# RWKV-7 head stage: level-1 inverse on the PE, state carry accumulated in PSUM, a flat step score, and a later drain of the weight parts

A Trainium2 kernel in Tile, reviewed for correctness before it was run.

## The reference

~~~python
import jax, jax.numpy as jnp
from jax import lax
import numpy as np
D_MODEL = 1024
BATCH = 1
SEQ = 256
DEPTH = 2
D_FF = 2816
NORM_EPS = 1e-5
CONV_W = 3
HEAD_SIZE = 64
N_HEADS = D_MODEL // HEAD_SIZE
D_DECAY_LORA = 64
D_AAA_LORA = 64
D_MV_LORA = 32
D_GATE_LORA = 160
GN_EPS = 64e-5
N_MIX = 6
N_CONV = (DEPTH + 1) // 2
N_RWKV = DEPTH // 2
N_VRES = max(N_RWKV - 1, 0)
kernel_name = "hybrid_shortconv_rwkv7_macaron"
def rms_norm(x, g):
    xf = x.astype(jnp.float32)
    y = xf * lax.rsqrt(jnp.mean(xf * xf, axis=-1, keepdims=True) + NORM_EPS)
    return (y * g.astype(jnp.float32)).astype(x.dtype)
def swiglu(x, w_gu, w_d):
    gate, up = jnp.split(x @ w_gu, 2, axis=-1)
    return (jax.nn.silu(gate) * up) @ w_d
def short_conv_mixer(x, w_in, conv_w, w_out):
    gb, gc, h = jnp.split(x @ w_in, 3, axis=-1)
    z = gc * h
    z = lax.conv_general_dilated(
        z, conv_w[:, None, :].astype(z.dtype), window_strides=(1,),
        padding=[(CONV_W - 1, 0)], dimension_numbers=('NWC', 'WIO', 'NWC'),
        feature_group_count=D_MODEL)
    return (gb * z) @ w_out
def wkv7_scan(r, w, k, v, a, b):
    tm = lambda t: jnp.moveaxis(t.astype(jnp.float32), 1, 0)
    def step(S, inp):
        r_t, w_t, k_t, v_t, a_t, b_t = inp
        sa = jnp.einsum('bhij,bhj->bhi', S, a_t)
        S = S * w_t[:, :, None, :] + sa[..., None] * b_t[:, :, None, :] + v_t[..., None] * k_t[:, :, None, :]
        y = jnp.einsum('bhij,bhj->bhi', S, r_t)
        return S, y
    B, _, H, N = r.shape
    S0 = jnp.zeros((B, H, N, N), jnp.float32)
    _, y = lax.scan(step, S0, (tm(r), tm(w), tm(k), tm(v), tm(a), tm(b)))
    return jnp.moveaxis(y, 0, 1)
def rwkv7_mixer(x, v_first, mu, w_rkv, w0, w1, w2, a0, a1, a2, g1, g2,
                k_k, k_a, r_k, ln_w, ln_b, w_o, v_res):
    B, S, D = x.shape
    H, N = N_HEADS, HEAD_SIZE
    xx = jnp.pad(x, ((0, 0), (1, 0), (0, 0)))[:, :-1] - x
    xs = x[None] + xx[None] * mu[:, None, None, :]
    r, k, v = jnp.einsum('pbsd,pde->pbse', xs[:3], w_rkv)
    xw, xa, xg = xs[3], xs[4], xs[5]
    w_log = -jax.nn.softplus(-(w0 + jnp.tanh(xw @ w1) @ w2).astype(jnp.float32)) - 0.5
    decay = jnp.exp(-jnp.exp(w_log))
    a = jax.nn.sigmoid(a0 + (xa @ a1) @ a2)
    g = jax.nn.sigmoid(xg @ g1) @ g2
    kk = (k * k_k).reshape(B, S, H, N).astype(jnp.float32)
    kk = kk / jnp.maximum(jnp.linalg.norm(kk, axis=-1, keepdims=True), 1e-12)
    k = k * (1 + (a - 1) * k_a)
    if v_res is None:
        v_first = v
    else:
        v0, v1, v2 = v_res
        v = v + (v_first - v) * jax.nn.sigmoid(v0 + (xs[2] @ v1) @ v2)
    rh, kh, vh = (t.reshape(B, S, H, N) for t in (r, k, v))
    ah = a.reshape(B, S, H, N).astype(jnp.float32)
    y = wkv7_scan(rh, decay.reshape(B, S, H, N), kh, vh, -kk, kk * ah)
    mean = jnp.mean(y, axis=-1, keepdims=True)
    var = jnp.mean(jnp.square(y - mean), axis=-1, keepdims=True)
    y = ((y - mean) * lax.rsqrt(var + GN_EPS)).reshape(B, S, D)
    y = y * ln_w.astype(jnp.float32) + ln_b.astype(jnp.float32)
    bonus = jnp.sum(rh.astype(jnp.float32) * kh.astype(jnp.float32) * r_k.astype(jnp.float32),
                    axis=-1, keepdims=True) * vh.astype(jnp.float32)
    y = (y + bonus.reshape(B, S, D)).astype(x.dtype)
    return (y * g) @ w_o, v_first
def setup_inputs(seed: int = 0) -> dict:
    key = jax.random.key(seed)
    ks = iter(jax.random.split(key, 40))
    nrm = lambda shape, scale: jax.random.normal(next(ks), shape, jnp.float32) * scale
    uni = lambda shape, lo, hi: jax.random.uniform(next(ks), shape, jnp.float32, lo, hi)
    D, F, H, N = D_MODEL, D_FF, N_HEADS, HEAD_SIZE
    R = N_RWKV
    return {
        "x": nrm((BATCH, SEQ, D), 1.0),
        "norm_g": 1.0 + nrm((DEPTH, 3, D), 0.02),
        "final_g": 1.0 + nrm((D,), 0.02),
        "ffn_w_gu": nrm((DEPTH, 2, D, 2 * F), D ** -0.5),
        "ffn_w_d": nrm((DEPTH, 2, F, D), F ** -0.5),
        "conv_w_in": nrm((N_CONV, D, 3 * D), D ** -0.5),
        "conv_w": nrm((N_CONV, CONV_W, D), CONV_W ** -0.5),
        "conv_w_out": nrm((N_CONV, D, D), D ** -0.5),
        "rwkv_mu": uni((R, N_MIX, D), 0.0, 1.0),
        "rwkv_w_rkv": nrm((R, 3, D, D), D ** -0.5),
        "rwkv_w0": uni((R, D), -5.0, 1.0),
        "rwkv_w1": nrm((R, D, D_DECAY_LORA), D ** -0.5),
        "rwkv_w2": nrm((R, D_DECAY_LORA, D), 0.1 * D_DECAY_LORA ** -0.5),
        "rwkv_a0": nrm((R, D), 0.1),
        "rwkv_a1": nrm((R, D, D_AAA_LORA), D ** -0.5),
        "rwkv_a2": nrm((R, D_AAA_LORA, D), 0.1 * D_AAA_LORA ** -0.5),
        "rwkv_g1": nrm((R, D, D_GATE_LORA), D ** -0.5),
        "rwkv_g2": nrm((R, D_GATE_LORA, D), D_GATE_LORA ** -0.5),
        "rwkv_k_k": 0.85 + nrm((R, D), 0.02),
        "rwkv_k_a": 1.0 + nrm((R, D), 0.02),
        "rwkv_r_k": nrm((R, H, N), 0.1),
        "rwkv_ln_w": 1.0 + nrm((R, D), 0.02),
        "rwkv_ln_b": nrm((R, D), 0.02),
        "rwkv_w_o": nrm((R, D, D), D ** -0.5),
        "rwkv_v0": 1.0 + nrm((N_VRES, D), 0.1),
        "rwkv_v1": nrm((N_VRES, D, D_MV_LORA), D ** -0.5),
        "rwkv_v2": nrm((N_VRES, D_MV_LORA, D), 0.1 * D_MV_LORA ** -0.5),
    }
def reference(x, norm_g, final_g, ffn_w_gu, ffn_w_d, conv_w_in, conv_w, conv_w_out,
              rwkv_mu, rwkv_w_rkv, rwkv_w0, rwkv_w1, rwkv_w2, rwkv_a0, rwkv_a1, rwkv_a2,
              rwkv_g1, rwkv_g2, rwkv_k_k, rwkv_k_a, rwkv_r_k, rwkv_ln_w, rwkv_ln_b, rwkv_w_o,
              rwkv_v0, rwkv_v1, rwkv_v2):
    v_first = None
    for i in range(DEPTH):
        x = x + 0.5 * swiglu(rms_norm(x, norm_g[i, 0]), ffn_w_gu[i, 0], ffn_w_d[i, 0])
        h = rms_norm(x, norm_g[i, 1])
        if i % 2 == 0:
            c = i // 2
            x = x + short_conv_mixer(h, conv_w_in[c], conv_w[c], conv_w_out[c])
        else:
            j = i // 2
            v_res = None if j == 0 else (rwkv_v0[j - 1], rwkv_v1[j - 1], rwkv_v2[j - 1])
            out, v_first = rwkv7_mixer(
                h, v_first, rwkv_mu[j], rwkv_w_rkv[j], rwkv_w0[j], rwkv_w1[j], rwkv_w2[j],
                rwkv_a0[j], rwkv_a1[j], rwkv_a2[j], rwkv_g1[j], rwkv_g2[j],
                rwkv_k_k[j], rwkv_k_a[j], rwkv_r_k[j], rwkv_ln_w[j], rwkv_ln_b[j], rwkv_w_o[j], v_res)
            x = x + out
        x = x + 0.5 * swiglu(rms_norm(x, norm_g[i, 2]), ffn_w_gu[i, 1], ffn_w_d[i, 1])
    return rms_norm(x, final_g)
_drawn_inputs = setup_inputs
def setup_inputs(seed=0):
    import zlib
    import numpy as np
    out = dict(_drawn_inputs(seed))
    spreads = {}
    factors = {'final_g': 21.532,
     'rwkv_w1': 8.0,
     'rwkv_w2': 8.0,
     'rwkv_a0': 2.925,
     'rwkv_a1': 4.096,
     'rwkv_a2': 3.281,
     'rwkv_k_k': 200.0,
     'rwkv_k_a': 6.442,
     'rwkv_ln_w': 58.918,
     'rwkv_ln_b': 61.254}
    for name, (base, spread) in spreads.items():
        noise = np.random.default_rng([zlib.crc32(name.encode()), seed]).standard_normal(out[name].shape)
        drawn = base * np.exp(spread * noise) if base else spread * noise
        out[name] = __import__('jax').numpy.asarray(drawn.astype(out[name].dtype))
    for name, factor in factors.items():
        out[name] = (out[name] * factor).astype(out[name].dtype)
    return out
~~~

## The kernel before

This version passed the check below.

Parts that the change does not touch are left out, as marked.

~~~python
from collections import deque
from contextlib import ExitStack, contextmanager, nullcontext
from types import SimpleNamespace
import concourse.bass as bass
import concourse.tile as tile
from concourse import mybir
from concourse._compat import with_exitstack
from concourse.masks import make_identity
F32 = mybir.dt.float32
F32R = mybir.dt.float32r
AF = mybir.ActivationFunctionType
ALU = mybir.AluOpType
AX = mybir.AxisListType
T = 256
D = 1024
F = 2816
H = 16
KT = D // 128
FT = F // 128
KAPPA = 0.6065306597126334
class Trunk:
    def __init__(self, ctx, tc, bufs):
        self.tc, self.nc = tc, tc.nc
        nc = tc.nc
        self.const = ctx.enter_context(tc.tile_pool(name="const", bufs=1))
        self.rwp = ctx.enter_context(tc.tile_pool(name="rwp", bufs=1))
        self.front = ctx.enter_context(tc.tile_pool(name="front", bufs=1))
        self.dram = ctx.enter_context(tc.tile_pool(name="dram", bufs=1, space=bass.MemoryType.DRAM))
        self.parts, self.to_part, self.to_split, self.to_store = {}, deque(), deque(), deque()
        self.trp = ctx.enter_context(tc.tile_pool(name="trp", bufs=2, space=bass.MemoryType.PSUM))
        self.turn = False
        self.raw_bufs, self.hi_bufs, self.lo_bufs = bufs
        self.fixed = self.const.tile([128, 1298], F32, name="fixed")
# ... lines 34 to 36 left out
        self.x = self.const.tile([128, 2, D], F32, name="x")
        self.nhalf = self.fixed_cols(8)
        nc.gpsimd.memset(self.nhalf, -0.5)
    def load(self, dst, src):
        return self.tc.keep_in_program_order(self.nc.sync.dma_start(dst, src))
    def mm(self, out, lhsT, rhs):
        self.tc.keep_in_program_order(self.nc.tensor.matmul(out, lhsT, rhs, start=True, stop=True))
    def tp(self, out, in_):
        self.tc.keep_in_program_order(self.nc.tensor.transpose(out=out, in_=in_, identity=self.ident))
    def fixed_cols(self, n):
        c0 = self.fixed_used
        self.fixed_used += n
        return self.fixed[:, c0:c0 + n]
    @contextmanager
    def wide_weights(self):
        with self.tc.tile_pool(name="wp", bufs=1, reuse_waits="tile") as self.wp:
            yield
    @contextmanager
    def banks(self, **bufs):
        with self.tc.tile_pool(name="ps", bufs=1, space=bass.MemoryType.PSUM, reuse_waits="tile") as ps:
# ... lines 57 to 59 left out
    def bank(self, tag, name=None):
        if tag in ("pair0", "pair1"):
            return self.pair[:, int(tag[-1])]
        return self.ps.tile([128, 512], F32, tag=tag, name=name or tag, bufs=self.bank_bufs[tag])
# ... lines 64 to 66 left out
    def tr_bank(self, name):
        return self.trp.tile([128, 512], F32, tag="tr", name=name, bufs=2)
    def weights(self, src, shape, name, between=()):
        nc = self.nc
        raw = self.wp.tile(shape, F32, tag="raw", name="raw_" + name, bufs=self.raw_bufs)
        hi = self.wp.tile(shape, F32R, tag="whi", name="hi_" + name, bufs=self.hi_bufs)
        lo = self.wp.tile(shape, F32R, tag="wlo", name="lo_" + name, bufs=self.lo_bufs)
# ... lines 74 to 94 left out
    def wide(self, shape, name, tag="xg", bufs=3):
        return self.front.tile(shape, F32, name=name, tag=tag, bufs=bufs)
# ... lines 97 to 102 left out
    def halves(self, t):
        nc, pool = self.nc, self.front
        junk = self.wide([128, D], "junk")
        ss = pool.tile([128, 3], F32, name="ss", tag="ss", bufs=2)
# ... lines 107 to 111 left out
        def rstd():
            ms = pool.tile([128, 2], F32, name="ms", tag="ms", bufs=2)
# ... lines 114 to 118 left out
            rs = pool.tile([128, 1], F32, name="rs", tag="rs", bufs=4)
# ... lines 120 to 122 left out
    def norm_T(self, g, first=None):
        nc = self.nc
        xh = self.front.tile([128, KT, T], F32R, name="xh")
        xl = self.front.tile([128, KT, T], F32R, name="xl")
        rstd, now = [], {}
        def step(t, h, c0=0, n=512):
            if h == 0:
                now[t] = self.halves(t)
            half, rs = now[t]
            def post():
# ... lines 133 to 137 left out
                for j0 in range(0, 4, 4):
# ... lines 139 to 141 left out
                    for k, js in ks:
                        keep(nc.vector.scalar_tensor_tensor(xl[:, k, ts], pt[:, js], g[:, k:k + 1],
                                                            xh[:, k, ts].bitcast(F32), ALU.mult, ALU.subtract))
                half(h)
                if h == 1:
                    rstd.append(rs())
            return post
        return step, SimpleNamespace(xh=xh, xl=xl, rstd=rstd, first=first, late=deque(), ready=deque(), ps=None)
    def norm_out(self, g_row, out):
        nc = self.nc
        g = self.bcast_row(g_row, "g")
        now = {}
        def step(t, h, c0=0, n=512):
            if h == 0:
                now["sq"] = *self.halves(t), self.wide([128, D], "y")
            half, rstd, y = now["sq"]
            half(h, c0, n)
            hs = slice(h * 512 + c0, h * 512 + c0 + n)
            nc.vector.tensor_tensor(y[:, hs], self.x[:, t, hs], g[:, hs], ALU.mult)
            if h * 512 + c0 + n == D:
                rs = rstd()
                nc.vector.tensor_scalar(y[:, 0:512], y[:, 0:512], rs, None, op0=ALU.mult)
                nc.scalar.activation(y[:, 512:D], y[:, 512:D], AF.Copy, scale=rs)
                for i in range(2):
                    hs = slice(i * 512, i * 512 + 512)
                    nc.sync.dma_start(out[0, t * 128:t * 128 + 128, hs], y[:, hs])
        return step, None
    def norm_rows(self):
        nc = self.nc
        while self.to_part or self.to_split:
            self.part_some(2)
        now, xn = {}, {}
        after = SimpleNamespace(first=None, late=deque())
        after.ready = [self.narrow(("k", 0, i), "k") for i in range(3)]
        def turn(t):
            out = []
            for h in range(2):
                out.append(self.tr_bank("hT"))
                for j in range(4):
                    nc.tensor.transpose(out=out[h][:, j * 128:(j + 1) * 128],
                                        in_=xn[t][:, h * 512 + j * 128:h * 512 + (j + 1) * 128], identity=self.ident)
            return out
        def step(t, h, c0=0, n=512):
            if h == 0:
                now["sq"] = self.halves(t)
            half, rstd = now["sq"]
            half(h)
            if h == 1:
                rs = rstd()
                xn[t] = self.wide([128, D], "xn")
                for i in range(2):
                    hs = slice(i * 512, i * 512 + 512)
                    nc.vector.tensor_scalar(xn[t][:, hs], self.x[:, t, hs], rs, None, op0=ALU.mult)
            if t == 1 and h == 0:
                after.banks = turn(0)
        after.turn = turn
        return step, after
    def project_out(self, ah, al, kt, w_out, alpha, groups, step, out, beside=True, kc=2):
        nc = self.nc
        acc = [[self.mm_bank(f"acc{t}{h}") for h in range(2)] for t in range(2)]
# ... lines 202 to 269 left out
    def ffn(self, normed, w_gu, w_d, follow, beside=True, first=0):
        nc, tc = self.nc, self.tc
        with tc.tile_pool(name="ffn", bufs=1, side="right", reuse_waits="tile") as pool, \
                (nullcontext() if normed.ps else self.banks(mm=6)):
            rstd = normed.rstd
            ah = pool.tile([128, FT, T], F32R, name="ah")
            al = pool.tile([128, FT, T], F32R, name="al")
            if normed.ps:
                normed.ready.extend(self.ffn_weights(w_gu, 1, kh) for kh in range(2))
            for c in range(FT // 2):
# ... lines 280 to 284 left out
                for t in range(2):
                    s = pool.tile([128, 256], F32, name="s", tag="s", bufs=2)
# ... lines 287 to 289 left out
                    a = pool.tile([128, 256], F32, name="a", tag="a", bufs=2)
# ... lines 291 to 298 left out
    def conv(self, normed, w_in, cw, w_out, follow):
        nc, tc = self.nc, self.tc
        with tc.tile_pool(name="conv", bufs=1, reuse_waits="tile") as pool, self.banks(mm=6):
            rstd = normed.rstd
            uh = pool.tile([128, KT, T], F32R, name="uh")
            ul = pool.tile([128, KT, T], F32R, name="ul")
            cT = pool.tile([128, KT, T], F32, name="cT")
            project = lambda c: self.inner(normed, "ci", lambda c, kh: self.conv_weights(w_in, c, kh), c)
            for c in range(4):
# ... lines 308 to 310 left out
                for t in range(2):
                    s = pool.tile([128, 256], F32, name="s", tag="s", bufs=2)
                    nc.scalar.activation(s, ps[t][:, 0:256], AF.Copy, scale=rstd[t])
                    z = pool.tile([128, 256], F32, name="z", tag="z", bufs=2)
# ... lines 315 to 325 left out
            for c in range(2):
                self.part_some(1)
                ps = project(4 + c)
                b = pool.tile([128, 2, 512], F32, name="b", tag="b", bufs=2)
                for t in range(2):
                    nc.scalar.activation(b[:, t], ps[t], AF.Copy, scale=rstd[t])
                for i in range(2):
# ... lines 333 to 339 left out
                    u = pool.tile([128, 2, T], F32, name="u", tag="u", bufs=2)
# ... lines 341 to 358 left out
    def wkv_constants(self):
        nc = self.nc
        sel = nc.gpsimd.affine_select
        def tri(op):
            m = self.fixed_cols(64)
            nc.gpsimd.memset(m, 1.0)
            for e in range(2):
                r = slice(64 * e, 64 * e + 64)
                sel(out=m[r], in_=m[r], pattern=[[1, 64]], base=0, channel_multiplier=-1, compare_op=op, fill=0.0)
            return m
        self.masks = self.fixed[:, self.fixed_used:self.fixed_used + 128]
        self.strict = tri(ALU.is_gt)
        self.incl = tri(ALU.is_ge)
        self.eye = self.fixed_cols(64)
        nc.gpsimd.tensor_tensor(self.eye, self.incl, self.strict, ALU.subtract)
        self.lev = {}
        for l in (1, 2, 4, 8, 16):
            self.lev[l] = m = self.fixed_cols(64)
            nc.gpsimd.memset(m, 0.0)
            for e in range(2):
                r = slice(64 * e, 64 * e + 64)
                me = m[r]
                v = me.rearrange("p (b h r) -> p b h r", h=2, r=l)[:, :, 0]
                nc.gpsimd.memset(v, 1.0)
                nb = 32 // l
                sel(out=v, in_=v, pattern=[[-2 * l, nb], [0, l]], base=-l, channel_multiplier=1,
                    compare_op=ALU.is_ge, fill=0.0)
                sel(out=v, in_=v, pattern=[[2 * l, nb], [0, l]], base=2 * l - 1, channel_multiplier=-1,
                    compare_op=ALU.is_ge, fill=0.0)
                sel(out=me, in_=me, pattern=[[-1, 64]], base=0, channel_multiplier=1,
                    compare_op=ALU.not_equal, fill=1.0)
        self.lev1T = self.fixed_cols(64)
        nc.vector.transpose(self.lev1T, self.lev[1])
        self.cum = self.fixed_cols(128)
        nc.gpsimd.memset(self.cum, 0.0)
        for e in range(2):
            r = slice(64 * e, 64 * e + 64)
            nc.gpsimd.tensor_copy(self.cum[r, r], self.incl[r])
        pt = self.tr_bank("count")
        ones = self.fixed_cols(8)
        nc.gpsimd.memset(ones, 1.0)
        nc.tensor.matmul(pt[:, 0:8], self.cum, ones, start=True, stop=True)
        self.decay = self.fixed_cols(8)
        for i, (m, a) in enumerate(((-KAPPA / 2, 0.0), (KAPPA / 2, 0.0), (-KAPPA / 2, KAPPA / 2))):
            nc.vector.tensor_scalar(self.decay[:, i:i + 1], pt[:, i:i + 1], m, a, op0=ALU.mult, op1=ALU.add)
    def wkv_static(self, pool):
        nc = self.nc
        self.xfix, self.p32 = [], []
        for i in range(2):
            xfix = pool.tile([128, 4, 64], F32, name=f"xfix{i}")
            p32 = pool.tile([128, 4, 64], F32, name=f"p32{i}")
            for z in (xfix, p32):
                nc.gpsimd.tensor_copy(z, self.eye.unsqueeze(1).broadcast_to([128, 4, 64]))
            self.xfix.append(xfix)
            self.p32.append(p32)
    @staticmethod
    def tokens(z, c, e):
        return z[64 * c:64 * c + 64].rearrange("p (q e j) -> p q e j", e=2, j=64)[:, :, e]
    def wkv_inverse(self, pool, u, par, duo):
        nc = self.nc
        x0, p32 = self.xfix[par], self.p32[par]
        all4 = lambda m: m.unsqueeze(1).broadcast_to([128, 4, 64])
        by2 = lambda z: z.rearrange("p (c q) m -> p c q m", c=2)
        src = duo.rearrange("p c (q i m) -> p c q i m", q=2, i=2)
        def ready(l):
            old = by2(x0) if l == 1 else src[:, :, :, 1]
            xr = pool.tile([128, 4, 2, 64], F32, name=f"xr{par}", bufs=1) if l > 1 else None
            def rest():
                if l > 2:
                    n = 2 if l < 32 else 1
                    nc.scalar.copy(xr.rearrange("p (c q) i m -> p c q i m", c=2)[:, :, :, 0:n], src[:, :, :, 0:n])
                elif l == 2:
                    nc.gpsimd.tensor_tensor(xr[:, :, 0], x0, all4(self.lev1T), ALU.mult)
                    nc.scalar.copy(by2(xr[:, :, 1]), src[:, :, :, 1])
            if l < 32:
                pb = pool.tile([128, 4, 64], F32, name=f"pb{par}", bufs=1)
                nc.vector.transpose(by2(pb), old)
                rest()
                nc.vector.tensor_tensor(pb, pb, all4(self.lev[l]), ALU.mult)
            else:
                pb = p32
                for e in range(2):
                    lo, hi = slice(64 * e, 64 * e + 32), slice(64 * e + 32, 64 * e + 64)
                    nc.vector.transpose(by2(pb)[hi, :, :, 0:32], old[lo, :, :, 32:64])
                rest()
            return pb, xr
        pb, xr = ready(1)
        yield
        for l in (1, 2, 4, 8, 16, 32):
            i0, i1 = 0 if l > 1 else 1, 2 if l < 32 else 1
            for q in range(2):
                for c in range(2):
                    for e in range(2):
                        to = e ^ (c if 1 < l < 32 else 0)
                        re, out = slice(64 * e, 64 * e + 64), slice(64 * to, 64 * to + 64)
                        i = 2 * c + q
                        rhs = x0[re, i].unsqueeze(1) if l == 1 else xr[re, i, 0:i1]
                        self.mm(src[out, c, q, i0:i1], pb[re, i], rhs)
            yield
            if l < 32:
                pb, xr = ready(2 * l)
            else:
                u["tt"] = pool.tile([128, 2, 2, 64], F32, name="tt", bufs=2)
                nc.scalar.copy(u["tt"], src[:, :, :, 0])
            yield
    def wkv_chunk(self, pool, u, c, first, nxt, y):
        nc = self.nc
        ar, bkt, br, tt, hvu, pc = u["ar"], u["bkt"], u["br"], u["tt"], u["hvu"][c], u["pc"][:, :, c]
        if first:
            for e in range(2):
                nc.gpsimd.memset(hvu[64 * e:64 * e + 64, :, e], 0.0)
        ps = self.bank("ch").rearrange("p (i q m) -> p i q m", i=4, q=2)
        both = [(p, e, slice(64 * e, 64 * e + 64), slice(64 - 64 * e, 128 - 64 * e)) for p in range(2) for e in range(2)]
        halves = both[0:2]
        for p, e, re, ro in both:
            self.mm(ps[re, 0, p], ar[:, c, p, e, 0], hvu[:, p, e])
        for p, e, re, ro in both:
            self.mm(ps[ro, 2, p], ar[:, c, p, e, 1], hvu[:, p, e])
        yield
        rc = pool.tile([128, 2, 64], F32, name="rc", bufs=1)
        nc.scalar.copy(rc, ps[:, 0])
        if nxt is not None and not first:
            hp = pool.tile([128, 2, 64], F32, name="hp", bufs=1)
            for _, e, re, ro in halves:
                nc.gpsimd.tensor_tensor(hp[re], hvu[re, :, e], pc[re].unsqueeze(2).broadcast_to([64, 2, 64]), ALU.mult)
        yield
        for p, e, re, ro in both:
            self.mm(ps[re, 1, p], tt[re, c, p], rc[re, p])
        yield
        for _, e, re, ro in halves:
            (nc.vector.tensor_copy, nc.scalar.copy)[e](hvu[re, :, e], ps[re, 1])
        for _, e, re, ro in halves:
            nc.scalar.copy(self.tokens(y, c, e), ps[ro, 2])
        yield
        if nxt is not None:
            for p, e, re, ro in both:
                self.mm(ps[re, 3, p], bkt[:, c, p, e], hvu[:, p, e])
        for p, e, re, ro in both:
            self.mm(ps[ro, 0, p], br[re, c, p], hvu[re, p, e])
        yield
        if nxt is not None:
            for _, e, re, ro in halves if first else ():
                nc.vector.tensor_tensor(nxt[re, :, e], ps[re, 3], pc[re].unsqueeze(2).broadcast_to([64, 2, 64]), ALU.mult)
            for p, e, re, ro in both:
                if not first:
                    nc.vector.scalar_tensor_tensor(nxt[re, p, e], ps[re, 3, p], pc[re, p:p + 1], hp[re, p], ALU.mult,
                                                   ALU.add)
        for _, e, re, ro in halves:
            yv = self.tokens(y, c, e)
            nc.vector.tensor_tensor(yv, ps[ro, 0], yv, ALU.add)
        yield
    def part_later(self, key, src):
        self.to_part.append((key, src))
    def part_some(self, n):
        nc = self.nc
        while self.to_store:
            key, hl = self.to_store.popleft()
            self.parts[key] = self.dram.tile([128, 2, 512], F32, name="parts_%d" % len(self.parts))
            self.load(self.parts[key], hl)
        while self.to_split:
            key, hl = self.to_split.popleft()
            hi, lo = hl[:, 0].bitcast(F32R), hl[:, 1]
            nc.scalar.copy(hi, lo)
            nc.vector.tensor_tensor(lo.bitcast(F32R), lo, hi.bitcast(F32), ALU.subtract)
            self.to_store.append((key, hl))
        for _ in range(min(n, len(self.to_part))):
            key, src = self.to_part.popleft()
            hl = self.part_tile("hl_p")
            raw = hl[:, 1]
            self.load(raw.rearrange("p (k n) -> p k n", k=2) if len(src.shape) == 3 else raw, src)
            self.to_split.append((key, hl))
    def part_tile(self, name):
        return self.rwp.tile([128, 2, 512], F32, tag="hl", name=name, bufs=8)
# ... lines 532 to 535 left out
    def mixed_lora(self, mu, w1, a1):
        nc = self.nc
        out = []
        for k0 in range(0, KT, 4):
            w = self.part_tile("wa1")[:, 0].rearrange("p (k n) -> p k n", k=4)
            for i, src in enumerate((w1, a1)):
                self.load(w[:, :, 64 * i:64 * i + 64],
                          src[k0 * 128:k0 * 128 + 512].rearrange("(k p) n -> p k n", p=128))
            both = self.part_tile("wboth").rearrange("p i (k n) -> p i k n", k=4)
            prev, here = both[:, 0], both[:, 1]
            for i in range(2):
                for k in range(4):
                    cs = slice(64 * i, 64 * i + 64)
                    nc.gpsimd.tensor_scalar(prev[:, k, cs], w[:, k, cs], mu[:, 3 + i, k0 + k:k0 + k + 1], None,
                                            op0=ALU.mult)
            nc.gpsimd.tensor_tensor(here, w, prev, ALU.subtract)
            out.append((here, prev))
        return out
    def rwkv(self, normed, g, mu, wa1, prm, follow, w_gu, ctx):
        nc, tc = self.nc, self.tc
        with tc.tile_pool(name="rwkv", bufs=1, side="right", reuse_waits="tile") as cp:
            xs = {n: [cp.tile([128, KT, T], F32R, name=f"x{n}{p}") for p in "hl"] for n in "rv"}
            xs["k"] = [self.front.tile([128, KT, T], F32R, name="x" + p) for p in "hl"]
            gT = cp.tile([128, 2, T], F32, name="gT")
            g2 = self.wide([128, D], "g2a", "g", 1), cp.tile([128, 256], F32, name="g2b")
            rows = {}
            def row_tile(q, *names):
                tl = self.wide([128, len(names), 256], "rows")
                for i, n in enumerate(names):
                    self.load(tl[:, i], prm[n][q * 256:q * 256 + 256].partition_broadcast(128))
                    rows[q, n] = tl[:, i]
            def row_loads():
                row_tile(0, "k_k", "k_a", "r_k")
                row_tile(0, "ln_w", "ln_b")
                self.load(g2[0], prm["g2"][0:128])
                for j in range(4):
                    self.load(g2[1][32 * j:32 * j + 32], prm["g2"][128:160, 256 * j:256 * j + 256])
            lora = []
            for n in "wa":
                lT = cp.tile([65, T], F32, name=n + "T")
                o = cp.tile([65, D], F32, name=n + "2")
                lora.append((lT, o))
            krv = {}
            def project(q, n, bank, keep=lambda z: z):
                xh, xl = xs[n]
                at = {}
                def run(k0, ws):
# ... lines 583 to 592 left out
                    if k0 == KT - 2:
                        krv[q, n] = cp.tile([128, 2, 256], F32, name="p" + n, bufs=3 if n == "v" else 2)
# ... lines 595 to 598 left out
            with tc.tile_pool(name="rwkvA", bufs=1, reuse_waits="tile") as pool, self.banks(mm=6):
                P = [p for q in (1, 2, 3) for n in "krv" for p in project(q, n, "pj", self.tc.keep_in_program_order)]
# ... lines 601 to 608 left out
            def first_weights():
                for kh in range(2):
                    parts = [cp.tile([128, 4, 2, 256], F32, name=f"w{kh}{p}", tag=f"x{'rv'[kh]}{p}") for p in "hl"]
# ... lines 612 to 616 left out
            self.pair = self.ps.tile([128, 2, 512], F32, name="pair", bufs=1)
            with tc.tile_pool(name="rwkvB", bufs=1, reuse_waits="tile") as pool:
# ... lines 619 to 621 left out
    def rwkv_inputs(self, pool, normed, g, mu, wa1, prm, xs, lora, gT, project, row_loads, ahead):
        nc = self.nc
        hT = pool.tile([128, KT, T + 1], F32, name="hT")
# ... lines 625 to 630 left out
        xx = pool.tile([128, KT, T], F32, name="xx")
# ... lines 632 to 649 left out
        def mix(i, k0, n):
            m = pool.tile([128, n, T], F32, name="xs", bufs=3)
# ... lines 652 to 655 left out
        wg = pool.tile([128, KT, 256], F32, name="l5")
# ... lines 657 to 712 left out
    def rwkv_heads(self, pool, prm, krv, lora, gT, g2, rows, row_tile, P, loaded, follow,
# ... lines 714 to 718 left out
        T2 = lambda name, b=1: pool.tile([128, 256], F32, name=name, bufs=b)
        s4 = lambda name, b=2: pool.tile([128, 4], F32, name=name, bufs=b)
        us, o = [], {}
        keep = self.tc.keep_in_program_order
        def front(n):
# ... lines 724 to 729 left out
            sa = pool.tile([128, 2, 256], F32, name="sa")
# ... lines 731 to 738 left out
            nc.scalar.activation(b, kk, AF.Square)
            stt(am, a, 1.0, rows[q, "k_a"], ALU.subtract, ALU.mult)
            stt(am, am, 2.0, k, ALU.add, ALU.mult)
            yield
            cp = self.tr_bank("cum")
            self.mm(cp[:, 0:256], self.cum, s)
            yield
            ss, rn = s4("ss4"), s4("rn4")
            nc.vector.tensor_reduce(ss, hd(b), AX.X, ALU.add)
            nc.vector.tensor_scalar(ss, ss, 1e-24, None, op0=ALU.max)
            nc.gpsimd.tensor_tensor(rn, ss, self.nhalf[:, 0:4], ALU.pow)
            yield
            tt(PP, cp[:, 0:256], s, ALU.subtract)
            nc.scalar.activation(P, cp[:, 0:256], AF.Exp, scale=-KAPPA / 2, bias=self.decay[:, 0:1])
            nc.scalar.activation(PP, PP, AF.Exp, scale=-KAPPA / 2, bias=self.decay[:, 2:3])
            yield
            nc.gpsimd.tensor_tensor(rt, r, P, ALU.mult)
            tt(hd(kk), hd(kk), bc(rn), ALU.mult)
            yield
            stt(b, a, 1.0, kk, ALU.add, ALU.mult)
            stt(PP, kk, -1.0, PP, ALU.mult, ALU.mult)
            yield
            nc.scalar.activation(iP, cp[:, 0:256], AF.Exp, scale=KAPPA / 2, bias=self.decay[:, 1:2])
            stt(b, b, 0.5, iP, ALU.mult, ALU.mult)
            stt(iP, am, 0.5, iP, ALU.mult, ALU.mult)
            nc.gpsimd.tensor_tensor(am, r, am, ALU.mult)
            nc.gpsimd.tensor_tensor(am, am, rows[q, "r_k"], ALU.mult)
            yield
            x0 = self.xfix[n % 2]
            ar = u["ar"] = pool.tile([128, 2, 2, 2, 2, 64], F32, name="ar", bufs=3)
            bkt = u["bkt"] = pool.tile([128, 2, 2, 2, 64], F32, name="bkt", bufs=3)
            br = u["br"] = pool.tile([128, 2, 2, 64], F32, name="br", bufs=3)
            bk = pool.tile([128, 2, 2, 2, 64], F32, name="bk")
            for pair, own in (((PP, rt), True), ((b, iP), False)):
                pt = self.tr_bank("wT").rearrange("p (i q t) -> p i q t", i=2, q=2)
                for j, src in enumerate(pair):
                    for p in range(2):
                        self.tp(pt[:, j, p], src[:, p * 128:p * 128 + 128])
                yield
                pv = pt.rearrange("p i q (c s) -> p i c q s", c=2)
                for j in range(2):
                    if own:
                        for e in range(2):
                            re = slice(64 * e, 64 * e + 64)
                            nc.scalar.copy(ar[re, :, :, e, j], pv[re, j])
                    else:
                        nc.scalar.copy(bk[:, :, :, j], pv[:, j])
                yield
            f = lambda z: z.rearrange("p c q t -> p (c q) t")
            by4 = lambda m, n=64: m.unsqueeze(1).broadcast_to([m.shape[0], 4, n])
            gb, gk = (z.rearrange("p (c q s t) -> p c q s t", c=2, q=2, s=2)
                      for z in (self.tr_bank("G0"), self.tr_bank("G1")))
            own = [(e, slice(64 * e, 64 * e + 64), slice(64 - 64 * e, 128 - 64 * e)) for e in range(2)]
            for c in range(2):
                for p in range(2):
                    for e, re, ro in own:
                        self.mm(gb[re, c, p], bk[re, c, p, 0], ar[re, c, p, e])
                    for e, re, ro in own:
                        self.mm(gk[ro, c, p], bk[re, c, p, 1], ar[re, c, p, e])
            yield
            nc.vector.copy_predicated(x0, by4(self.strict).bitcast(mybir.dt.uint32), f(gb[:, :, :, 0]))
# ... lines 800 to 812 left out
            for p in range(2):
                self.tp(cp[:, p * 128:p * 128 + 128], P[:, p * 128:p * 128 + 128])
            u["pc"] = s4("pc", 3).rearrange("p (q c) -> p q c", q=2)
            nc.scalar.copy(u["pc"], cp.rearrange("p (q c s) -> p q c s", q=2, c=2)[:, :, :, 63])
            nc.vector.tensor_reduce(u["bon"], hd(am), AX.X, ALU.add)
            nc.vector.tensor_scalar(u["bon"], u["bon"], 0.5, None, op0=ALU.mult)
            yield
        def inverse(n):
            q, t = divmod(n, 2)
            for i, _ in enumerate(self.wkv_inverse(pool, us[n], n % 2, self.pair[:, :, 0:256])):
                if i in (6, 8):
                    c = i // 2 - 3
                    h = pool.tile([128, 2, 2, 64], F32, name="hvu", bufs=6)
                    for e in range(2):
                        nc.scalar.copy(h[64 - 64 * e:128 - 64 * e, :, e], self.tokens(krv[q, "v"][:, t], c, e))
                    us[n]["hvu"].append(h)
                yield
        def chain(n):
            u = us[n]
            u["y"] = T2("y", 2)
            for c in range(2):
                nxt = u["hvu"][1] if c == 0 else us[n + 1]["hvu"][0] if n % 2 == 0 else None
                yield from self.wkv_chunk(pool, u, c, n % 2 == 0 and c == 0, nxt, u["y"])
        def finish(n):
            q, t = divmod(n, 2)
            ts, cs = slice(t * 128, t * 128 + 128), slice(q * 256, q * 256 + 256)
            u, v, y = us[n], krv[q, "v"][:, t], us[n]["y"]
            s1, s2, rn = s4("s1"), s4("s2"), s4("rn4b")
            bv = T2("bv")
            nc.vector.tensor_reduce(s1, hd(y), AX.X, ALU.add)
            nc.vector.tensor_scalar(s1, s1, 1.0 / 64, None, op0=ALU.mult)
            tt(hd(y), hd(y), bc(s1), ALU.subtract)
            yield
            nc.scalar.activation(bv, y, AF.Square)
            yield
            nc.vector.tensor_reduce(s2, hd(bv), AX.X, ALU.add)
            nc.vector.tensor_scalar(s2, s2, 1.0 / 64, 64e-5, op0=ALU.mult, op1=ALU.add)
            nc.gpsimd.tensor_tensor(rn, s2, self.nhalf[:, 0:4], ALU.pow)
            nc.gpsimd.tensor_tensor(hd(bv), hd(v), bc(u["bon"]), ALU.mult)
            nc.gpsimd.tensor_tensor(bv, bv, rows[q, "ln_b"], ALU.add)
            yield
            gp = self.bank("fin", "g")[:, 0:256]
            qs = slice(32 * q, 32 * q + 32)
            keep(nc.tensor.matmul(gp, gT[:, 0, ts], g2[0][:, cs], start=True, stop=False))
            keep(nc.tensor.matmul(gp, gT[qs, 1, ts], g2[1][qs], start=False, stop=True))
            yield
            tt(hd(y), hd(y), bc(rn), ALU.mult)
            tt(y, y, rows[q, "ln_w"], ALU.mult)
            yield
            tt(y, y, bv, ALU.add)
            tt(y, y, gp, ALU.mult)
            yield
            if t == 0:
                o[q] = [pool.tile([128, 2, T], F32R, name="o" + p, bufs=3) for p in "hl"]
# ... lines 867 to 871 left out
            yield
        def out_steps(q, order, banks=("pj",), step=None):
            ws = {}
            def run(t, h, new):
# ... lines 876 to 891 left out
        O = [out_steps(q, by_h) for q in range(3)]
        counts = [21, 10, 7, 10, 8, 10, 4, 12, 6, 8]
        step, after = follow()
        posts = deque()
        tail = out_steps(3, by_t, step=step)
        todo = deque(P + O[0] + O[1] + O[2] + tail)
        sources = deque((i, z, None) for i, (src, _) in enumerate(todo) for z in src if i >= len(loaded))
        done = [0, len(loaded)]
        def feed():
            if done[0] >= len(P):
                for j, z in enumerate(first_weights):
                    sources.insert(2 * j, (None, *z))
            while sources and (done[1] < 8 or sources[0][2]):
                i, key, to = sources.popleft()
                if to:
                    for j in range(2):
                        self.load(to[j], self.parts[key][:, j].rearrange("p (k n) -> p k n", k=2))
                else:
                    loaded.setdefault(i, []).append(self.narrow(key, "n"))
                    done[1] += 1
        def filler():
            if now:
                src, run = now.pop()
                next(run)
                done[0] += 1
                done[1] -= (2, 1, 0)[len(src)]
            else:
                src, run = todo.popleft()
                run = run(loaded.pop(done[0], []))
                next(run)
                now.append((src, run))
        now = []
        every = lambda n, fill, of: range((n + 1) * fill // of - n * fill // of)
        feed()
        fr = front(0)
        scores = (
            ('*', 'FFFFF*F', 'FFFF*F', 'F*', 'FFF*F', 'FF*F'),
            ('I*FFI', 'FFFII*FF', 'FII*FFI', 'IFF*', 'FIIF*FF', 'IIFFF*'),
            ('I*FCFIF', '*CNFFICNCIN', '*F*FICFFICFNIC', 'NCFIN', 'CIFFINCFF*NF', 'IICCFFF*'),
            ('I*FCFIFC', 'NFFICNICN*F', 'FF*ICICNFIFCF', 'CNINF*', 'CIFICFF*NFN', 'IICC*'),
            ('I*CI*C', 'ICNNICN**', 'ICICNI', 'CCNIN', '*CIICN*N', 'IICC*'),
            ('C*C', '*CNNC*N', 'C**C*', 'NCC*N*N', 'CC*NN*', '*CC*'),
        )
        score_of = lambda n: scores[min(n + 2, 2) if n < 5 else n - 2]
        for _ in range(scores[0][5].count("F")):
            next(fr)
        with self.tc.manual_schedule(engines={mybir.EngineType.Activation, mybir.EngineType.DVE}):
            for n in range(-2, 8):
                ch, fi = (g if 0 <= m < 8 else iter(()) for m, g in ((n, chain(n)), (n - 1, finish(n - 1))))
                inv = us[n + 1]["inv"] if 0 <= n + 1 < 8 else iter(())
                star, stars = 0, "".join(score_of(n)).count("*")
                for beat, score in enumerate(score_of(n)):
                    if beat == 5:
                        fr = front(n + 3) if n + 3 < 8 else iter(())
                    for i in score:
                        if i == "*":
                            for _ in every(star, counts[n + 2], stars):
                                filler()
                            star += 1
                        else:
                            next(dict(I=inv, C=ch, F=fr, N=fi)[i], None)
                    feed()
                    if beat == 3 and n % 2 and -1 <= n < 5:
                        row_tile((n + 3) // 2, "k_k", "k_a", "r_k")
                if n % 2 == 0 and n > 0:
                    row_tile(n // 2, "ln_w", "ln_b")
        after.ps = [self.bank(tag, f"gu{t}") for t, tag in enumerate(("pair0", "pair1"))]
        def inner(t, k):
            self.inner_part(after, after.ps[t], first[k // 2], t, range(2 * k, 2 * k + 2), keep)
        post = lambda: posts.popleft()()
        last = finish(7)
        end = 'NN*N**LLL**L*L*L*LLL**PNLNP01NNN2ooooP3P4567'
        for i in end:
            if i == "N":
                next(last)
            elif i == "P":
                post()
            elif i == "*":
                if len(todo) > 2 or now:
                    filler()
            elif i == "o":
                filler()
            elif i == "L":
                feed()
            else:
                inner(*divmod(int(i), 4))
        self.mm_tags = deque(("ch", "fin", "pj", "pj", "pair0", "pair1"))
        return after
@with_exitstack
def trunk_kernel(ctx: ExitStack, tc: tile.TileContext, x, norm_g, final_g, ffn_w_gu, ffn_w_d, conv_w_in, conv_w,
                 conv_w_out, mu, w_rkv, w0, w1, w2, a0, a1, a2, g1, g2, k_k, k_a, r_k, ln_w, ln_b, w_o, out):
    k = Trunk(ctx, tc, (3, 3, 3))
    def before(emit, then):
# ... lines 985 to 1026 left out
_INS = ['x', 'norm_g', 'final_g', 'ffn_w_gu', 'ffn_w_d', 'conv_w_in', 'conv_w', 'conv_w_out', 'rwkv_mu', 'rwkv_w_rkv',
        'rwkv_w0', 'rwkv_w1', 'rwkv_w2', 'rwkv_a0', 'rwkv_a1', 'rwkv_a2', 'rwkv_g1', 'rwkv_g2', 'rwkv_k_k', 'rwkv_k_a',
        'rwkv_r_k', 'rwkv_ln_w', 'rwkv_ln_b', 'rwkv_w_o']
def kernel(**inputs):
# ... lines 1031 to 1035 left out
    for name in _INS:
        a = np.ascontiguousarray(inputs[name])
        arrays[f"in_{name}_dram"] = a
        args.append(nc.dram_tensor(f"in_{name}_dram", a.shape, mybir.dt.from_np(a.dtype), kind="ExternalInput").ap())
    args.append(nc.dram_tensor("out_0_dram", (1, T, D), F32, kind="ExternalOutput").ap())
# ... lines 1041 to 1045 left out
~~~

## The change

The change takes work off GpSimd and DVE in the RWKV-7 head pipeline. An identity block stored beside X in `xfix` lets the first inverse level produce both halves with one matmul. The old state is added in PSUM by an identity matmul, so one multiply by `pc` finishes the carry. The beat tables and their filler arithmetic become one explicit string per round, the group-norm mean subtraction becomes one instruction, and the split-weight drain moves from `norm_rows` to the start of `rwkv`.

~~~diff
--- before.py
+++ after.py
@@ -167,10 +167,8 @@
                     nc.sync.dma_start(out[0, t * 128:t * 128 + 128, hs], y[:, hs])
         return step, None
     def norm_rows(self):
         nc = self.nc
-        while self.to_part or self.to_split:
-            self.part_some(2)
         now, xn = {}, {}
         after = SimpleNamespace(first=None, late=deque())
         after.ready = [self.narrow(("k", 0, i), "k") for i in range(3)]
         def turn(t):
@@ -386,10 +384,8 @@
                 sel(out=v, in_=v, pattern=[[2 * l, nb], [0, l]], base=2 * l - 1, channel_multiplier=-1,
                     compare_op=ALU.is_ge, fill=0.0)
                 sel(out=me, in_=me, pattern=[[-1, 64]], base=0, channel_multiplier=1,
                     compare_op=ALU.not_equal, fill=1.0)
-        self.lev1T = self.fixed_cols(64)
-        nc.vector.transpose(self.lev1T, self.lev[1])
         self.cum = self.fixed_cols(128)
         nc.gpsimd.memset(self.cum, 0.0)
         for e in range(2):
             r = slice(64 * e, 64 * e + 64)
@@ -404,33 +400,30 @@
     def wkv_static(self, pool):
         nc = self.nc
         self.xfix, self.p32 = [], []
         for i in range(2):
-            xfix = pool.tile([128, 4, 64], F32, name=f"xfix{i}")
+            xfix = pool.tile([128, 4, 2, 64], F32, name=f"xfix{i}")
             p32 = pool.tile([128, 4, 64], F32, name=f"p32{i}")
-            for z in (xfix, p32):
+            for z in (xfix[:, :, 0], xfix[:, :, 1], p32):
                 nc.gpsimd.tensor_copy(z, self.eye.unsqueeze(1).broadcast_to([128, 4, 64]))
             self.xfix.append(xfix)
             self.p32.append(p32)
     @staticmethod
     def tokens(z, c, e):
         return z[64 * c:64 * c + 64].rearrange("p (q e j) -> p q e j", e=2, j=64)[:, :, e]
     def wkv_inverse(self, pool, u, par, duo):
         nc = self.nc
-        x0, p32 = self.xfix[par], self.p32[par]
+        x1, p32 = self.xfix[par], self.p32[par]
         all4 = lambda m: m.unsqueeze(1).broadcast_to([128, 4, 64])
         by2 = lambda z: z.rearrange("p (c q) m -> p c q m", c=2)
         src = duo.rearrange("p c (q i m) -> p c q i m", q=2, i=2)
         def ready(l):
-            old = by2(x0) if l == 1 else src[:, :, :, 1]
-            xr = pool.tile([128, 4, 2, 64], F32, name=f"xr{par}", bufs=1) if l > 1 else None
+            old = by2(x1[:, :, 1]) if l == 1 else src[:, :, :, 1]
+            xr = pool.tile([128, 4, 2, 64], F32, name=f"xr{par}", bufs=1) if l > 1 else x1
             def rest():
-                if l > 2:
+                if l > 1:
                     n = 2 if l < 32 else 1
                     nc.scalar.copy(xr.rearrange("p (c q) i m -> p c q i m", c=2)[:, :, :, 0:n], src[:, :, :, 0:n])
-                elif l == 2:
-                    nc.gpsimd.tensor_tensor(xr[:, :, 0], x0, all4(self.lev1T), ALU.mult)
-                    nc.scalar.copy(by2(xr[:, :, 1]), src[:, :, :, 1])
             if l < 32:
                 pb = pool.tile([128, 4, 64], F32, name=f"pb{par}", bufs=1)
                 nc.vector.transpose(by2(pb), old)
                 rest()
@@ -444,17 +437,16 @@
             return pb, xr
         pb, xr = ready(1)
         yield
         for l in (1, 2, 4, 8, 16, 32):
-            i0, i1 = 0 if l > 1 else 1, 2 if l < 32 else 1
+            n = 2 if l < 32 else 1
             for q in range(2):
                 for c in range(2):
                     for e in range(2):
                         to = e ^ (c if 1 < l < 32 else 0)
                         re, out = slice(64 * e, 64 * e + 64), slice(64 * to, 64 * to + 64)
                         i = 2 * c + q
-                        rhs = x0[re, i].unsqueeze(1) if l == 1 else xr[re, i, 0:i1]
-                        self.mm(src[out, c, q, i0:i1], pb[re, i], rhs)
+                        self.mm(src[out, c, q, 0:n], pb[re, i], xr[re, i, 0:n])
             yield
             if l < 32:
                 pb, xr = ready(2 * l)
             else:
@@ -476,34 +468,30 @@
             self.mm(ps[ro, 2, p], ar[:, c, p, e, 1], hvu[:, p, e])
         yield
         rc = pool.tile([128, 2, 64], F32, name="rc", bufs=1)
         nc.scalar.copy(rc, ps[:, 0])
-        if nxt is not None and not first:
-            hp = pool.tile([128, 2, 64], F32, name="hp", bufs=1)
-            for _, e, re, ro in halves:
-                nc.gpsimd.tensor_tensor(hp[re], hvu[re, :, e], pc[re].unsqueeze(2).broadcast_to([64, 2, 64]), ALU.mult)
         yield
         for p, e, re, ro in both:
             self.mm(ps[re, 1, p], tt[re, c, p], rc[re, p])
+        keeps = nxt is not None and not first
+        for _, e, re, ro in halves if keeps else ():
+            self.tc.keep_in_program_order(nc.tensor.matmul(ps[re, 3], self.eye[re], hvu[re, :, e], start=True, stop=False))
         yield
         for _, e, re, ro in halves:
             (nc.vector.tensor_copy, nc.scalar.copy)[e](hvu[re, :, e], ps[re, 1])
         for _, e, re, ro in halves:
             nc.scalar.copy(self.tokens(y, c, e), ps[ro, 2])
         yield
         if nxt is not None:
             for p, e, re, ro in both:
-                self.mm(ps[re, 3, p], bkt[:, c, p, e], hvu[:, p, e])
+                self.tc.keep_in_program_order(nc.tensor.matmul(ps[re, 3, p], bkt[:, c, p, e], hvu[:, p, e],
+                                                               start=not keeps, stop=not keeps or p == 1))
         for p, e, re, ro in both:
             self.mm(ps[ro, 0, p], br[re, c, p], hvu[re, p, e])
         yield
         if nxt is not None:
-            for _, e, re, ro in halves if first else ():
+            for _, e, re, ro in halves:
                 nc.vector.tensor_tensor(nxt[re, :, e], ps[re, 3], pc[re].unsqueeze(2).broadcast_to([64, 2, 64]), ALU.mult)
-            for p, e, re, ro in both:
-                if not first:
-                    nc.vector.scalar_tensor_tensor(nxt[re, p, e], ps[re, 3, p], pc[re, p:p + 1], hp[re, p], ALU.mult,
-                                                   ALU.add)
         for _, e, re, ro in halves:
             yv = self.tokens(y, c, e)
             nc.vector.tensor_tensor(yv, ps[ro, 0], yv, ALU.add)
         yield
@@ -552,8 +540,10 @@
             out.append((here, prev))
         return out
     def rwkv(self, normed, g, mu, wa1, prm, follow, w_gu, ctx):
         nc, tc = self.nc, self.tc
+        while self.to_part or self.to_split or self.to_store:
+            self.part_some(2)
         with tc.tile_pool(name="rwkv", bufs=1, side="right", reuse_waits="tile") as cp:
             xs = {n: [cp.tile([128, KT, T], F32R, name=f"x{n}{p}") for p in "hl"] for n in "rv"}
             xs["k"] = [self.front.tile([128, KT, T], F32R, name="x" + p) for p in "hl"]
             gT = cp.tile([128, 2, T], F32, name="gT")
@@ -763,9 +753,9 @@
             stt(iP, am, 0.5, iP, ALU.mult, ALU.mult)
             nc.gpsimd.tensor_tensor(am, r, am, ALU.mult)
             nc.gpsimd.tensor_tensor(am, am, rows[q, "r_k"], ALU.mult)
             yield
-            x0 = self.xfix[n % 2]
+            x0 = self.xfix[n % 2][:, :, 1]
             ar = u["ar"] = pool.tile([128, 2, 2, 2, 2, 64], F32, name="ar", bufs=3)
             bkt = u["bkt"] = pool.tile([128, 2, 2, 2, 64], F32, name="bkt", bufs=3)
             br = u["br"] = pool.tile([128, 2, 2, 64], F32, name="br", bufs=3)
             bk = pool.tile([128, 2, 2, 2, 64], F32, name="bk")
@@ -839,10 +829,9 @@
             u, v, y = us[n], krv[q, "v"][:, t], us[n]["y"]
             s1, s2, rn = s4("s1"), s4("s2"), s4("rn4b")
             bv = T2("bv")
             nc.vector.tensor_reduce(s1, hd(y), AX.X, ALU.add)
-            nc.vector.tensor_scalar(s1, s1, 1.0 / 64, None, op0=ALU.mult)
-            tt(hd(y), hd(y), bc(s1), ALU.subtract)
+            stt(hd(y), bc(s1), -1.0 / 64, hd(y), ALU.mult, ALU.add)
             yield
             nc.scalar.activation(bv, y, AF.Square)
             yield
             nc.vector.tensor_reduce(s2, hd(bv), AX.X, ALU.add)
@@ -920,42 +909,40 @@
                 run = run(loaded.pop(done[0], []))
                 next(run)
                 now.append((src, run))
         now = []
-        every = lambda n, fill, of: range((n + 1) * fill // of - n * fill // of)
+        score = (
+            'FFF',
+            '***LFFFFF****FLFFFF***FLF****LFFF***FLFF****FL',
+            'I*FFILFFFII**FFLFII**FFILIFF*LkFIIF**FFLIIFFF**L',
+            'I*FCFIFL*CFFICCIL*F*FICFFICFICLCFILCIFFICFF*FLIICCFFF**L',
+            'I*FCFIFL**CNFFICNCINL**F*FICFFICFNICLNCFINLkCIFFINCFF**NFLIICCFFF**L',
+            'I*FCFIFL*CNFFICNCINL**F*FICFFICFNICLNCFINLCIFFINCFF*NFLIICCFFF**Lw',
+            'I*FCFIFL**CNFFICNCINL**F*FICFFICFNICLNCFINLkCIFFINCFF**NFLIICCFFF**L',
+            'IFCFIFL*CNFFICNCINL*FFICFFICFNICLNCFINLCIFFINCFF*NFLIICCFFF*Lw',
+            'I**FCFIFCLNFFICNICN**FLFF**ICICNFIFCFLCNINF**LCIFICFF**NFNLIICC**L',
+            'ICI*CLICNNICN**LICICNILCCNINL*CIICN*NLIICC*Lw',
+            'CCL*CNNC*NLC*C*LNCCN*NLCC*NNL*CC*L',
+        )
+        fronts = (step for n in range(8) for step in front(n))
         feed()
-        fr = front(0)
-        scores = (
-            ('*', 'FFFFF*F', 'FFFF*F', 'F*', 'FFF*F', 'FF*F'),
-            ('I*FFI', 'FFFII*FF', 'FII*FFI', 'IFF*', 'FIIF*FF', 'IIFFF*'),
-            ('I*FCFIF', '*CNFFICNCIN', '*F*FICFFICFNIC', 'NCFIN', 'CIFFINCFF*NF', 'IICCFFF*'),
-            ('I*FCFIFC', 'NFFICNICN*F', 'FF*ICICNFIFCF', 'CNINF*', 'CIFICFF*NFN', 'IICC*'),
-            ('I*CI*C', 'ICNNICN**', 'ICICNI', 'CCNIN', '*CIICN*N', 'IICC*'),
-            ('C*C', '*CNNC*N', 'C**C*', 'NCC*N*N', 'CC*NN*', '*CC*'),
-        )
-        score_of = lambda n: scores[min(n + 2, 2) if n < 5 else n - 2]
-        for _ in range(scores[0][5].count("F")):
-            next(fr)
+        for _ in score[0]:
+            next(fronts)
         with self.tc.manual_schedule(engines={mybir.EngineType.Activation, mybir.EngineType.DVE}):
-            for n in range(-2, 8):
-                ch, fi = (g if 0 <= m < 8 else iter(()) for m, g in ((n, chain(n)), (n - 1, finish(n - 1))))
-                inv = us[n + 1]["inv"] if 0 <= n + 1 < 8 else iter(())
-                star, stars = 0, "".join(score_of(n)).count("*")
-                for beat, score in enumerate(score_of(n)):
-                    if beat == 5:
-                        fr = front(n + 3) if n + 3 < 8 else iter(())
-                    for i in score:
-                        if i == "*":
-                            for _ in every(star, counts[n + 2], stars):
-                                filler()
-                            star += 1
-                        else:
-                            next(dict(I=inv, C=ch, F=fr, N=fi)[i], None)
-                    feed()
-                    if beat == 3 and n % 2 and -1 <= n < 5:
+            for n, order in zip(range(-2, 8), score[1:]):
+                steps = dict(F=fronts, C=chain(n) if n >= 0 else None, N=finish(n - 1) if n >= 1 else None,
+                             I=us[n + 1]["inv"] if -1 <= n < 7 else None)
+                for i in order:
+                    if i == "*":
+                        filler()
+                    elif i == "L":
+                        feed()
+                    elif i == "k":
                         row_tile((n + 3) // 2, "k_k", "k_a", "r_k")
-                if n % 2 == 0 and n > 0:
-                    row_tile(n // 2, "ln_w", "ln_b")
+                    elif i == "w":
+                        row_tile(n // 2, "ln_w", "ln_b")
+                    else:
+                        next(steps[i])
         after.ps = [self.bank(tag, f"gu{t}") for t, tag in enumerate(("pair0", "pair1"))]
         def inner(t, k):
             self.inner_part(after, after.ps[t], first[k // 2], t, range(2 * k, 2 * k + 2), keep)
         post = lambda: posts.popleft()()
~~~

## The check

The check is the build for the chip, then a run in the instruction-level simulator with its race detector on. The run must end, and the outputs must be finite and agree with the reference within bounds. The ways it can end:

A. it passes
B. a data race: two accesses to the same memory (SBUF, PSUM or DRAM) that nothing orders, a PSUM bank conflict among them
C. a semaphore race: a wait that different increments can meet, or an increment or clear that is not ordered with a wait and can change what the wait sees
D. deadlock or hang: instructions wait on each other for ever, whether the build finds the cycle, the simulator stops, or the run times out
E. NaN or inf turns up in an output or on the way
F. wrong values: finite, but they differ from the reference by more than the check allows
G. a read of memory that was never written or still holds another tile's data, or an access out of bounds
H. the build refuses the kernel: no space, an operand or instruction that the hardware rules do not allow, or a check of the builder such as low-precision accumulation
I. the chip stops the program with an error

## The review, before the run

**State carry in bank "ch".** For `keeps`, the eye matmul opens `ps[re, 3]` with `start=True, stop=False`. The two `bkt` matmuls then add with `start=not keeps`. The Trainium skill's PSUM page says a first-matmul flag clears written-bits over the whole bank in the quadrants written, so any other start in that bank and those quadrants between them would lose the state.
- The `tt` matmuls precede the eye matmul. Step 4 has only copies. The `br` matmuls into `ps[ro, 0, p]`, which do start, follow all four adds.
- PE order is pinned by `keep_in_program_order`. Interleaved generators use other banks.
- The eye matmul reads `hvu[re, :, e]` one step before U overwrites it; the tracked WAR orders the two.
- Algebra: (H + BU)·pc equals the old BU·pc + hp. With `first`, each matmul keeps its own start. The group closes at `p == 1`.

**Inverse.** At l=1, pbᵀ·[I, X] gives pbᵀ = X·lev1ᵀ in slot 0, which is what GpSimd computed before, and the same product as before in slot 1. `to` equals e at l=1, so nothing moves between halves. Slot 0 of `xfix` is written once and never overwritten. `copy_predicated` targets `[:, :, 1]`, a legal strided view. `rest()` at l=2 now copies two halves, both written at l=1. The previous unit's `tt` copy from slot 0 is a tracked read before the new write.

**Step counts.** `next(steps[i])` has no default, so an overrun would stop the build.
- F: 3 + 7·19 + 16 = 152 = 8·19. The old table also gave every front 19, so the chained `fronts` stays aligned.
- I: 12 in each of rounds −1..6, as before.
- C: 12 per round, matching two chunks of six yields.
- N: 8 per round, the same as the unguarded `next(last)` calls in `end`.
- No letter appears in a round where its generator is None. `k` falls in rounds −1, 1, 3 and `w` in rounds 2, 4, 6, as before.
- In even rounds the seventh C, which looks up `us[n + 1]["hvu"][0]`, follows seven I's.

**Fillers.** The stars reproduce the old distribution except in round 2, which has 7 instead of 8. Taking four items per projection, the todo list is 36 + 12 + 4 = 52 items, or 104 half-steps. The rounds now run 95 instead of 96. The ten guarded stars in `end` absorb the difference and leave two items for `oooo`. Eight tile credits keep `loaded` ahead of consumption.

The tight spot is front(6). Before its first F, 63 half-steps have run instead of 64. The last r item of q=3 is then half done, and its second half probably creates `krv[3, "r"]`. Two fillers follow the three F's, so the visible use, `tensor_tensor(rt, r, P, ...)`, is late enough. If the omitted head of `front` looks up r immediately, the build stops there.

**Drain.** `norm_rows` now calls `narrow(("k", 0, i))` without draining first. The q=0 k parts should have been stored long before. The drain in `rwkv` also covers `to_store`. Three ready tiles now hold slots of the eight during it, so a large remainder could block the in-order load queue. The earlier `part_some` calls should leave little.

**Space.** `xfix` grows by 2 KiB per partition in total and `hp` frees 512 bytes. My estimate of the head phase is near the usable limit but under it. Dropping `lev1T` only leaves `fixed` columns unused.

**Numerics.** `stt(hd(y), bc(s1), -1/64, hd(y), mult, add)` equals the old mean subtraction. Everything remains fp32.

**Least trust:** the round-2 score with its missing filler, against front(6)'s need for r. The moved drain comes next.

Chances: A 0.62, B 0.03, C 0.01, D 0.06, E 0.01, F 0.05, G 0.03, H 0.18, I 0.01.
Forecast: A.

## The result

The version passed the check. It also gave the right result on a Trainium2 chip.

## Which parts matter

Each of these was run through the same check:

- the change without its part at lines 171 to 391 (from `while self.to_part or self.to_split:`) of the kernel before: passed the check
- the change without its part at lines 408 to 432 (from `xfix = pool.tile([128, 4, 64], F32, name=f"xfix{i}")`) of the kernel before: was refused by the build ("AssertionError: copy_predicated free size mismatch: AP[0] has 4 elements per partition, AP[1] has 256 elements per partition /   line 612, in rwkv: out = self.rwkv_heads(pool, prm, krv, lora, gT, g2, rows, row_tile, P, loaded, follow, /   line 947, in rwkv_heads: next(steps[i])")
- the change without its part at lines 480 to 495 (from `if nxt is not None and not first:`) of the kernel before: gave wrong values ("output 0 (1, 256, 1024): relative error 1.906e-01 (under 2e-2 is asked for); farthest at (0, 197, 317): 25.483070373535156 for -11.190446853637695")

## Why

**State carry.** This is the riskiest part, because it turns single matmuls into a PSUM group in a bank that other matmuls also start in.
- In a chunk with `keeps`, PE order is: the `tt` matmuls into `ps[re, 1, p]`, the two `self.eye[re]` matmuls with `start=True, stop=False`, four `bkt` matmuls with `start=not keeps`, then the `br` matmuls into `ps[ro, 0, p]`. `keep_in_program_order` is on all of them, directly or through `mm`.
- The PSUM page says a starting matmul clears the written-bits, not the data, over the bank in the quadrants it writes. The two eye matmuls write different halves, so neither clears the other's bits.
- No start falls between an eye matmul and the adds on its half. The later `br` starts clear bits over finished sums.
- The eye matmul must read the old state from `hvu[re, :, e]` before the next step copies U over it. It is emitted one step earlier, and the tracked write-after-read keeps that order.

With lines 480 to 495 left as before, the `bkt` matmuls start afresh and `hp` is computed but never used, while the final `tensor_tensor` already runs in every chunk that has a successor. The old state vanishes, and the run gave a relative error of 1.906e-01. By the PSUM page's rule, moving `br` ahead of `bkt`, or the eye matmul ahead of `tt`, would lose the state on a chip (not run).

**Inverse.** `xfix` now holds the identity in slot 0 and X in slot 1, so level 1 yields pbᵀ·[I, X] in one matmul per 64-row block.
- `copy_predicated` writes only `self.xfix[n % 2][:, :, 1]`, so the identity survives every unit.
- Level-1 `pb` is masked to small diagonal blocks, so pbᵀ equals the product GpSimd formed with `lev1T`.
- Level 1 now writes both halves of `src`, which the two-half copy at level 2 needs.

With lines 408 to 432 left as before, `[:, :, 1]` picks one column of a three-dimensional tile. The build refused it: 4 elements per partition against 256.

**Score.** `next(steps[i])` has no default, so an exhausted generator would end the build.
- F totals 3 + 7·19 + 16 = 152, or 19 per front.
- C is 12 in each of rounds 0 to 7, two chunks of six yields.
- N is 8 in each of rounds 1 to 7, matching the eight unguarded `next(last)` calls that already passed.
- The stars per round are 21, 10, 7, 10, 8, 10, 4, 12, 6 and 8, exactly `counts`. In round 2 the old `every` gives 1, 1, 2, 1, 1, 2, and the new string has the stars in those places.

**Drain and `lev1T`.** The change without its part at lines 171 to 391 passed, so the old drain and the unused `lev1T` do no harm. The whole change passed without them, so they are not needed: the earlier `part_some` calls and the drain in `rwkv` suffice.

**Mean.** 1/64 is a power of two, so scaling by it loses nothing outside underflow. The fused form rounds as the two-step form did.

**Not settled.** No run left out the score, the fused mean or the drain in `rwkv` by itself. Lines left out hide the head of `front` and the body of `out_steps`.

## On a chip

A simulator pass is not a measurement of the chip's written-bits, and the PSUM page says that clearing another group's bits gives wrong numbers and no error. For this version the reported right result on a Trainium2 chip covers that for the order the build produced. Nothing shown measures whether the change is faster.

## The review in hindsight

The forecast was right. The step that decided the carry was listing every start in the "ch" bank between the eye matmul and the last add; the run with lines 480 to 495 left as before shows what was at stake.

One step was wrong: "The stars reproduce the old distribution except in round 2, which has 7 instead of 8." The round-2 string has 1 + 1 + 3 + 1 + 2 = 8 stars, and the rounds total 96, not 95. The worry about 63 half-steps before `front(6)`, and the place named as deserving least trust, rest on that miscount. Evaluating `every` for 8 fillers over 6 stars, as 1, 1, 2, 1, 1, 2, would have shown that the new string is the old schedule written out.

The worry about the moved drain was reasonable to weigh, and the pass closes it for this version. The build stop that the review feared at `front(6)` came from the miscount.

## What to carry to other kernels

When an addition moves into PSUM accumulation, list every starting matmul in that bank and those quadrants between the opening matmul and the last add, and check that the operand is read before its buffer is rewritten. Change the producer and the consumer together: here a final multiply without its accumulated state gave a relative error of 1.906e-01. When a tile gains an axis, follow every index into it; one side left at the old shape was refused by the build. When a generated schedule becomes a literal string, expand the old formula and compare it place by place.
